# A change to a kernel

A Trainium2 kernel in Tile. Each change is traced through the code before it is run; then its result is given, and at the end why.

## The inputs

From the reference program:

~~~python
D_MODEL = 2048
BATCH = 1
SEQ = 256
DEPTH = 1
DEC_BATCH = 1
DEC_SEQ = 1024
PAST_LEN = 128
N_MEM = 256
D_MIX = D_MODEL
EPS = 1e-6
SSD_WIDTH = D_MIX // 2
SSD_HEAD_DIM = 64
SSD_HEADS = SSD_WIDTH // SSD_HEAD_DIM
SSD_GROUPS = 2
SSD_STATE = 128
SSD_CHUNK = 128
D_CONV = 5
CONV_CH = SSD_WIDTH + 2 * SSD_GROUPS * SSD_STATE
DT_MIN = 1e-3
DT_MAX = 1e-1
ATT_WIDTH = D_MIX // 4
ATT_HEAD_DIM = 64
ATT_HEADS = ATT_WIDTH // ATT_HEAD_DIM
ATT_KV_HEADS = 2
WINDOW = 128
BLOCK = 128
MEM_WIDTH = D_MIX - SSD_WIDTH - ATT_WIDTH
MEM_HEADS = 4
MEM_HEAD_DIM = MEM_WIDTH // MEM_HEADS
IN_SIZES = (CONV_CH, SSD_WIDTH, 2 * SSD_HEADS,
            ATT_HEADS * ATT_HEAD_DIM, ATT_KV_HEADS * ATT_HEAD_DIM, ATT_KV_HEADS * ATT_HEAD_DIM, ATT_WIDTH,
            MEM_WIDTH, MEM_WIDTH)
D_IN = sum(IN_SIZES)
kernel_name = 'hymba_bidir_ssd_swa_mem_encoder'
_drawn_inputs = setup_inputs
def setup_inputs(seed: int = 0) -> dict:
    key = jax.random.key(seed)
    ks = jax.random.split(key, 24)
    f32 = jnp.float32
    def nrm(k, shape, scale):
        return jax.random.normal(k, shape, f32) * scale
    u = jax.random.uniform(ks[8], (DEPTH, 2, SSD_HEADS), f32)
    dt0 = jnp.exp(u * (math.log(DT_MAX) - math.log(DT_MIN)) + math.log(DT_MIN))
    return {
        'x_prompt': nrm(ks[0], (BATCH, SEQ, D_MODEL), 1.0),
        'x_sample': nrm(ks[1], (DEC_BATCH, DEC_SEQ, D_MODEL), 1.0),
        'mem_prompt': nrm(ks[2], (BATCH, N_MEM, D_MODEL), 1.0),
        'mem_sample': nrm(ks[3], (DEC_BATCH, N_MEM, D_MODEL), 1.0),
        'norm_g': 1.0 + nrm(ks[4], (DEPTH, D_MODEL), 0.02),
        'w_in': nrm(ks[5], (DEPTH, D_MODEL, D_IN), D_MODEL ** -0.5),
        'conv_w': nrm(ks[6], (DEPTH, D_CONV, CONV_CH), D_CONV ** -0.5),
        'conv_b': nrm(ks[7], (DEPTH, CONV_CH), 0.02),
        'dt_bias': dt0 + jnp.log(-jnp.expm1(-dt0)),
        'a_log': jnp.log(jax.random.uniform(ks[9], (DEPTH, 2, SSD_HEADS), f32, minval=1.0, maxval=16.0)),
        'd_skip': 1.0 + nrm(ks[10], (DEPTH, SSD_HEADS), 0.02),
        'ssd_norm_g': 1.0 + nrm(ks[11], (DEPTH, SSD_WIDTH), 0.02),
        'q_norm_g': 1.0 + nrm(ks[12], (DEPTH, ATT_HEAD_DIM), 0.02),
        'k_norm_g': 1.0 + nrm(ks[13], (DEPTH, ATT_HEAD_DIM), 0.02),
        'sink': nrm(ks[14], (DEPTH, ATT_HEADS), 0.5),
        'mem_norm_g': 1.0 + nrm(ks[15], (DEPTH, D_MODEL), 0.02),
        'w_mem_kv': nrm(ks[16], (DEPTH, D_MODEL, 2 * MEM_WIDTH), D_MODEL ** -0.5),
        'mq_norm_g': 1.0 + nrm(ks[17], (DEPTH, MEM_HEAD_DIM), 0.02),
        'mk_norm_g': 1.0 + nrm(ks[18], (DEPTH, MEM_HEAD_DIM), 0.02),
        'w_out': nrm(ks[19], (DEPTH, D_MIX, D_MODEL), D_MIX ** -0.5),
    }
def setup_inputs(seed=0):
    import zlib
    import numpy as np
    out = dict(_drawn_inputs(seed))
    spreads = {}
    factors = {'norm_g': 3.399,
     'conv_b': 2.924,
     'd_skip': 8.0,
     'ssd_norm_g': 4.785,
     'q_norm_g': 8.0,
     'k_norm_g': 8.0,
     'sink': 8.0,
     'mem_norm_g': 8.0,
     'mq_norm_g': 8.0,
     'mk_norm_g': 8.0}
    for name, (base, spread) in spreads.items():
        noise = np.random.default_rng([zlib.crc32(name.encode()), seed]).standard_normal(out[name].shape)
        drawn = base * np.exp(spread * noise) if base else spread * noise
        out[name] = __import__('jax').numpy.asarray(drawn.astype(out[name].dtype))
    for name, factor in factors.items():
        out[name] = (out[name] * factor).astype(out[name].dtype)
    return out
~~~

## The kernel

This version passes the check below. Parts that the changes do not touch are left out, as marked.

~~~python
import math
from collections import deque
from contextlib import ExitStack
import concourse.bass as bass
import concourse.tile as tile
from concourse import mybir
from concourse.masks import make_identity
from concourse._compat import with_exitstack
F32 = mybir.dt.float32
F32R = mybir.dt.float32r
BF16 = mybir.dt.bfloat16
I32 = mybir.dt.int32
# ... lines 13 to 16 left out
P = 128
D = 2048
KT = D // P
NT = 10
NS = 8
EPS = 1e-6
HP = (30, 100, 100)
MR = ((1.75, 0), (1.75, 0))
# ... lines 25 to 31 stand in the diff
UNITS = (0, 4, 1, 5, 2, 6, 7, 3, 8, 9)
C_X, C_Z, C_DT, C_Q, C_K, C_V, C_ZA, C_MQ, C_ZM = 0, 1536, 2560, 2592, 3104, 3232, 3360, 3872, 4384
R_G, R_MG, R_SG, R_CB, R_CW, R_N = 0, 16, 32, 40, 52, 112
@with_exitstack
def hymba_encoder_kernel(
    ctx: ExitStack,
    tc: tile.TileContext,
    x_prompt, x_sample, mem_prompt, mem_sample, dt_bias, a_log, d_skip, q_norm_g, k_norm_g, sink,
    mq_norm_g, mk_norm_g, x_turned, mem_turned, w_in_laid, w_in_pairs, w_mem_laid, w_out_laid, w_out_pairs, vecs,
    y_first, y_turned,
):
    nc = tc.nc
    V, A, G, T, S = nc.vector, nc.scalar, nc.gpsimd, nc.tensor, nc.sync
# ... lines 45 to 49 left out
    cp = ctx.enter_context(tc.tile_pool(name="cp", bufs=1))
    xp = ctx.enter_context(tc.tile_pool(name="xp", bufs=1))
    wp = ctx.enter_context(tc.tile_pool(name="wp", bufs=3))
    rp = ctx.enter_context(tc.tile_pool(name="rp", bufs=2))
    ev = ctx.enter_context(tc.tile_pool(name="ev", bufs=2))
    sm = ctx.enter_context(tc.tile_pool(name="sm", bufs=2))
    early, beside = ExitStack(), ExitStack()
    fin = early.enter_context(tc.tile_pool(name="early", bufs=1))
    acc = ctx.enter_context(tc.tile_pool(name="acc", bufs=5, space=bass.MemoryType.PSUM))
    mix = ctx.enter_context(tc.tile_pool(name="mix", bufs=3, space=bass.MemoryType.PSUM))
    dr = ctx.enter_context(tc.tile_pool(name="dr", bufs=1, space=bass.MemoryType.DRAM))
# ... lines 61 to 78 left out
    carry = const([P, 12, 4], "carry")
    def dram(shape, name):
        return dr.tile(shape, F32, tag=name, name=name)
    xbc_d = dram([12, P, NT * P], "xbc_d")
    z_d = [[dram([P, 512], f"z{c}_{t}") for t in range(NT)] for c in range(2)]
    zT_d = [[dram([P, 4, 640], f"zT{c}_{g}") for g in range(2)] for c in range(2)]
    q_d = [dram([P, 512], f"q_{t}") for t in range(NT)]
    mq_d = [dram([P, 512], f"mq_{t}") for t in range(NT)]
    k_d = [dram([P, P], f"k_{t}") for t in range(NT)]
    oT_d = [[dram([P, 4, 640], f"oT{c}_{g}") for g in range(2)] for c in range(4)]
# ... lines 89 to 94 left out
    def rsqrt(dst, src, scale, n):
        G.tensor_scalar(out=dst, in0=src, scalar1=scale, scalar2=EPS, op0=ALU.mult, op1=ALU.add)
# ... lines 97 to 101 left out
    lanes = (deque(), deque())
    turn = [0]
    done = set()
    def queue(lane, fn, ts):
        for t in ts:
            lanes[lane].append(((fn.__name__, t), fn(t)))
    marks = []
    def step(lane):
        name, gen = lane[0]
        try:
            with ExitStack() as st:
                for ins in marks:
                    st.enter_context(tc.issue_after(ins))
                next(gen)
        except StopIteration:
            lane.popleft()
            done.add(name)
    owed = [0.0, 0.0]
    def pump(rates):
        for i in range(2):
            owed[i] = owed[i] + rates[i] if lanes[i] else 0.0
        while max(owed) >= 1:
# ... lines 124 to 128 left out
    def need(fn, ts):
        for t in ts:
            while (fn.__name__, t) not in done:
                step(next(x for x in lanes if any(nm == (fn.__name__, t) for nm, _ in x)))
    cur = {}
    pend, loaded = deque(), deque()
# ... lines 135 to 138 left out
    def fill_direct(q, j, src, gain=None, n=640, norm=False):
# ... lines 140 to 159 left out
    def w_laid(src, n):
        def load(k, raw):
            S.dma_start(raw, src[k])
# ... lines 163 to 167 left out
    def w_in_rows(name):
        return w_laid(laid_in(name), W_AT[name][1])
# ... lines 170 to 175 left out
    def block_tok(w, nt, evac, before_last=None, feats=range(KT), places=range(KT)):
        load, n = w
        ps = [acc.tile([P, 512], F32, tag="acc", name="acc") for _ in range(nt)]
        hls = {}
        for k in range(KT):
            raw = wp.tile([P, 512], F32, tag="wraw", name="wraw", bufs=RB)
            load(feats[k], raw[:, :n])
            with tc.high_priority(offset=HP[2]):
                h = wp.tile([P, 512], F32R, tag="wh", name="wh", bufs=WB)
                l = wp.tile([P, 512], F32R, tag="wl", name="wl", bufs=WB)
                wsplit(raw[:, :n], h[:, :n], l[:, :n])
            hls[k] = h, l
            if k == KT - 2:
                continue
            if k == KT - 1 and before_last is not None:
                before_last(k)
            for t in range(nt):
                for k_ in ((k - 1, k) if k == KT - 1 else (k,)):
                    q, m = divmod(places[k_], 4)
                    h, l = hls[k_]
                    sh = cur["H", q][:, m, t * P:(t + 1) * P]
                    sl = cur["L", q][:, m, t * P:(t + 1) * P]
                    T.matmul(ps[t][:, :n], sh, h[:, :n], start=(k_ == 0), stop=False)
                    T.matmul(ps[t][:, :n], sh, l[:, :n], start=False, stop=False)
                    T.matmul(ps[t][:, :n], sl, h[:, :n], start=False, stop=(k_ == KT - 1))
                if k == KT - 1:
                    with tc.high_priority(offset=HP[0]):
                        evac(t, ps[t])
            if k == KT - 1:
                yield k - 1
            yield k
    def block_feat(name, evac):
        ps = [[acc.tile([P, 512], F32, tag="acc", name="acc") for _ in range(2)] for _ in range(2)]
        src = laid_in(name)
        hls = {}
        for kk in range(KT // 2):
            raw = wp.tile([P, 512], F32, tag="wraw", name="wraw", bufs=RB)
            S.dma_start(raw, src[kk])
            with tc.high_priority(offset=HP[2]):
                h = wp.tile([P, 2, 256], F32R, tag="wh", name="wh", bufs=WB)
                l = wp.tile([P, 2, 256], F32R, tag="wl", name="wl", bufs=WB)
                wsplit(raw, h.rearrange("p a c -> p (a c)"), l.rearrange("p a c -> p (a c)"))
            hls[kk] = h, l
            if kk == KT // 2 - 2:
                continue
            tail = kk == KT // 2 - 1
            for kks in ([(kk - 1, kk)] if tail else [(kk,)]):
                for f in range(2):
                    for k in [2 * x + j for x in kks for j in range(2)]:
                        q, m = divmod(k, 4)
                        sh, sl = [x[:, k % 2, f * P:(f + 1) * P] for x in hls[k // 2]]
                        for half in range(2):
                            c = slice(half * 320, half * 320 + 320)
                            o = ps[f][half][:, :320]
                            T.matmul(o, sh, cur["H", q][:, m, c], start=(k == 0), stop=False)
                            T.matmul(o, sh, cur["L", q][:, m, c], start=False, stop=False)
                            T.matmul(o, sl, cur["H", q][:, m, c], start=False, stop=(k == KT - 1))
                    if tail and f == 0:
                        with tc.high_priority(offset=HP[1]):
                            evac(0, ps[0])
            for k in range(2 * kks[0], 2 * kk + 2):
                yield k
        with tc.high_priority(offset=HP[1]):
            evac(1, ps[1])
    def ev_gate(c, base):
        def f(i, ps):
            z = ev.tile([P, 512], F32, tag="evt" if i % 2 else "evu", name="zs")
            A.activation(z, ps, AF.Tanh, scale=0.5)
            V.scalar_tensor_tensor(out=z, in0=z, scalar=1.0, in1=ps, op0=ALU.add, op1=ALU.mult)
            S.dma_start(z_d[c][base + i], z)
        return f
    def ev_gateT(c, grp, f0):
        def f(fc, ps):
            z = ev.tile([P, 640], F32, tag="evu", name="zs")
            for b in range(2):
                zb, p = z[:, b * 320:b * 320 + 320], ps[b][:, :320]
                A.activation(zb, p, AF.Tanh, scale=0.5)
                V.scalar_tensor_tensor(out=zb, in0=zb, scalar=1.0, in1=p, op0=ALU.add, op1=ALU.mult)
            S.dma_start(zT_d[c][grp][:, f0 + fc, :], z)
        return f
    def ev_raw(dst, base):
        def f(i, ps):
            z = ev.tile([P, 512], F32, tag="evt" if i % 2 else "evu", name="qs")
            A.activation(z, ps, AF.Copy)
            S.dma_start(dst[base + i], z)
        return f
    def ev_dtkv(base):
        def f(i, ps):
            t = base + i
            r = ev.tile([P, P], F32, tag="evt" if i % 2 else "evu", name="kraw")
            A.activation(r, ps[:, 32:160], AF.Copy)
            S.dma_start(k_d[t], r)
# ... lines 268 to 298 stand in the diff
            V.tensor_copy(u[:, 0:4], carry[:, fc, :])
            V.memset(u[:, 388:392], 0.0)
            V.memset(u[:, 648:650], 0.0)
# ... lines 302 to 309 stand in the diff
            if t in (0, 3):
                yt = rp.tile([P, 640], F32, tag="ch", name="yt", bufs=CH)[:, :512]
            else:
                yt = ev.tile([P, 512], F32, tag="evt" if t == 2 else "evu", name="yt")
            S.dma_start(yt, xrow(t)[:, c0:c0 + 512])
            V.tensor_add(yt, ps, yt)
            S.dma_start(y_first[t * P:(t + 1) * P, c0:c0 + 512], yt)
# ... lines 317 to 319 left out
    def ev_mk(i, ps):
        kr = ev.tile([P, 512], F32, tag="evt" if i % 2 else "evu", name="mkr")
        A.activation(kr, ps, AF.Copy)
        S.dma_start(mr_d[i], kr)
    def ev_mv(i, ps):
        o = ev.tile([P, 512], F32, tag="evt" if i % 2 else "evu", name="mvo")
        A.activation(o, ps, AF.Copy)
        S.dma_start(mv_d[:, i, :], o)
# ... lines 328 to 333 stand in the diff
        rm = rx[:, 10 + i:11 + i]
        A.activation(sq, kr, AF.Square, scale=rm)
        V.reduce_sum(out=ss, in_=hv(sq, 4), axis=AX.X)
        r = sm.tile([P, 4], F32, tag="s4", name="r", bufs=4)
        rsqrt(r, ss, 1.0 / P, 4)
        yield
        yield
        V.scalar_tensor_tensor(out=hv(kr, 4), in0=hv(kr, 4), scalar=rm, in1=hb(r, 4, P), op0=ALU.mult, op1=ALU.mult)
        V.tensor_mul(hv(kr, 4), hv(kr, 4), gm.unsqueeze(1).broadcast_to([P, 4, P]))
# ... lines 343 to 356 left out
    def mem_values(b):
# ... lines 358 to 360 left out
        for a in range(2):
            V.tensor_scalar(out=mv[:, a, :], in0=mv[:, a, :], scalar1=rx[:, 10 + 2 * b + a:11 + 2 * b + a],
                            scalar2=None, op0=ALU.mult)
        yield
    def mem_swap(_):
# ... lines 366 to 372 left out
    def k_prep(t):
# ... lines 374 to 379 left out
        V.reduce_sum(out=ss, in_=hv(sq, 2), axis=AX.X)
# ... lines 381 to 385 left out
        V.tensor_mul(r3, r3, gq.unsqueeze(1).broadcast_to([P, 2, 64]))
# ... lines 387 to 406 left out
    def dt_prep(t0):
        grp = t0 // 5
# ... lines 409 to 416 left out
        V.scalar_tensor_tensor(out=e, in0=x, scalar=-1.0, in1=x, op0=ALU.mult, op1=ALU.min)
        A.activation(e, e, AF.Exp)
        V.tensor_scalar(out=s, in0=e, scalar1=2.0, scalar2=None, op0=ALU.add)
        V.reciprocal(out=s, in_=s)
        V.tensor_mul(s, s, e)
        V.tensor_mul(w, s, s)
        V.tensor_scalar(out=e, in0=w, scalar1=1.0 / 17, scalar2=None, op0=ALU.mult)
        for c in (15, 13, 11, 9, 7, 5, 3):
            V.scalar_tensor_tensor(out=e, in0=e, scalar=1.0 / c, in1=w, op0=ALU.add, op1=ALU.mult)
        V.scalar_tensor_tensor(out=e, in0=e, scalar=1.0, in1=s, op0=ALU.add, op1=ALU.mult)
        V.tensor_scalar(out=e, in0=e, scalar1=2.0, scalar2=None, op0=ALU.mult)
        V.scalar_tensor_tensor(out=x, in0=x, scalar=0.0, in1=e, op0=ALU.max, op1=ALU.add)
        yield
        da = e
        V.tensor_mul(t5(da), dt_all[:, ts, :], aneg.unsqueeze(1).broadcast_to([P, 5, 32]))
        yield
        V.tensor_scalar(out=w, in0=x, scalar1=1e-30, scalar2=None, op0=ALU.max)
        V.tensor_scalar(out=l, in0=w.bitcast(I32), scalar1=math.log(2.0) / 2 ** 23, scalar2=-126.957 * math.log(2.0),
                        op0=ALU.mult, op1=ALU.add)
# ... lines 436 to 448 left out
        for _ in range(2):
# ... lines 450 to 471 left out
    def attn(t):
# ... lines 473 to 478 left out
        grp, ti = divmod(t, 5)
# ... lines 480 to 486 left out
        V.reduce_sum(out=ss, in_=hv(sq), axis=AX.X)
        r = sm.tile([P, 8], F32, tag="s8", name="qr", bufs=4)
        rsqrt(r, ss, 1.0 / 64, 8)
        for _ in range(3):
# ... lines 491 to 513 left out
        def scores(rr):
            lg = mp.tile([P, 2, 384], F32, tag="lg", name="lg", bufs=2)
            for kv in range(2):
                h = 4 * kv + rr
                ps = psum("psc")
                st = qT[kv][:, rr * P:(rr + 1) * P]
# ... lines 520 to 585 left out
    def mem_attn(t):
        grp, ti = divmod(t, 5)
# ... lines 588 to 594 left out
        V.reduce_sum(out=ss, in_=hv(sq, 4), axis=AX.X)
# ... lines 596 to 613 left out
        def scores(hp):
# ... lines 615 to 627 left out
            for j in range(2):
                A.activation(pr[:, j * 256:(j + 1) * 256], ps[:, j * 256:(j + 1) * 256], AF.Exp,
                             bias=m[:, j:j + 1], accum_out=den[:, j:j + 1])
# ... lines 631 to 673 left out
    def ssd_up(t):
        first = t in (0, NS)
        last = t in (NS - 1, NT - 1)
        tok = slice(t * P, (t + 1) * P)
# ... lines 678 to 684 left out
        for _ in range(6 if t == 0 else 8 if t == 4 else 3):
# ... lines 686 to 700 left out
        V.reduce_sum(out=cbd, in_=cd2, axis=AX.X)
# ... lines 702 to 730 left out
        for g in range(2):
# ... lines 732 to 765 left out
            if not first:
# ... lines 767 to 771 left out
                st = wb("st")
# ... lines 773 to 837 left out
    def norm_ssd():
        if "y" in last_y:
            t, ys, rs = last_y.pop("y")
# ... lines 841 to 852 left out
    def ssd_down(t):
        first = t in (0, NS)
        last = t in (NS - 1, NT - 1)
        tok = slice(t * P, (t + 1) * P)
# ... lines 857 to 861 left out
        for g in range(2):
# ... lines 863 to 867 left out
            st = None
            if not first:
                st = state[:, c] if last else wb("st2")
# ... lines 871 to 877 left out
        for g in range(2):
            c = slice(g * 512, (g + 1) * 512)
            y, z, st = ld[g]
            if not last:
# ... lines 882 to 887 left out
            A.activation(z, y, AF.Square, scale=0.5, accum_out=ss[:, g:g + 1])
            if not first and not last:
                V.tensor_mul(hv(state[:, c]), hv(state[:, c]), hb(cd_all[:, t, 16 + 8 * g:24 + 8 * g], 8, 64))
                V.tensor_add(state[:, c], state[:, c], st)
# ... lines 892 to 895 left out
        rs = sm.tile([P, 2], F32, tag="s2", name="yrs", bufs=4)
        rsqrt(rs, ss, 1.0 / 512, 2)
        G.tensor_scalar(out=rs, in0=rs, scalar1=0.5, scalar2=None, op0=ALU.mult)
        last_y["y"] = t, [x[0] for x in ld], rs
        yield
        if first:
            for _ in range(3):
# ... lines 903 to 910 left out
    raw, sums, rows = {}, {}, {}
    def seven_load(k):
        q, j = divmod(k, 4)
        raw[k] = [rp.tile([P, 640], F32, tag="ch", name=n, bufs=CH) for n in ("ra", "rb_")]
        S.dma_start(raw[k][0], oT_d[q][1][:, j, :])
        S.dma_start(raw[k][1], oT_d[2 + q][1][:, j, :])
    def seven_sums(k):
        a, b = raw[k]
        A.activation(b, b, AF.Copy, scale=vec[:, R_SG + k:R_SG + k + 1])
        a, b = hv(a, 2), hv(b, 2)
        t, u = sums[k] = [fin.tile([P, 2, 320], F32, tag="tt", name="tt", bufs=4) for _ in range(2)]
# ... lines 922 to 924 left out
    def in_two(k, c, src):
        h, l = [x[:, c] for x in rows[k]]
        A.activation(h, src, AF.Copy)
        V.tensor_sub(l, src, h.bitcast(F32))
    def seven_rows(k):
        if k < 4:
            rows[k] = [fin.tile([P, 7, 320], F32R, tag=f"{n}{k}", name=n, bufs=1) for n in ("rH", "rL")]
        else:
            rows[k] = [xp.tile([P, 8, 320], F32R, tag=f"x{n}{k - 4}", name=f"r{n}") for n in "HL"]
        a, b = raw.pop(k)
# ... lines 935 to 939 left out
    for k in range(8):
        at = 2 * k - 5 if k < 4 else 4 * k - 13 if k < 7 else 13
        end = 16 if k == 7 else at
        for j, f, args in ((at - 2, seven_load, ()), (at, seven_sums, ()), (end, seven_rows, ()),
                           (end + 1, seven_split, (0,)), (end + 2, seven_split, (1,))):
            plan.setdefault(j, []).append((f, k) + args)
    def beside_step(j):
        with ExitStack() as st:
            for ins in marks:
                st.enter_context(tc.issue_after(ins))
            for f, *args in sorted(plan.get(j, ()), key=lambda x: (x[0] is seven_load, x[1])):
                f(*args)
    def ev_pair(u):
        r0, r1 = [ev.tile([P, 2, 320], F32, tag=n, name="yr") for n in ("evt", "evu")]
# ... lines 954 to 957 left out
        def add(out, ps, x):
            V.tensor_tensor(out=out, in0=ps, in1=x, op=ALU.add)
        def f(p, ps):
            if p == 1:
                A.activation(w[:, 0], ps, AF.Copy)
                add(r0[:, 0], ps, r0[:, 0])
            elif p == 2:
                add(r0[:, 0], ps, r0[:, 0])
            elif p == 6:
                add(w[:, 0], ps, w[:, 0])
            elif p == 5:
                add(w[:, 1], ps, w[:, 0])
                add(r0[:, 1], w[:, 1], r0[:, 1])
                add(r1, w, r1)
            elif p == 3:
                add(r0[:, 1], ps, r0[:, 1])
                S.dma_start(hv(y_turned[rows_[0], :], 2), r0)
            elif p == 7:
                add(r1, ps.unsqueeze(1).broadcast_to([P, 2, 320]), r1)
                S.dma_start(y_turned[rows_[1], 320:], r1[:, 1])
            else:
                add(r1[:, 0], ps, r1[:, 0])
                S.dma_start(y_turned[rows_[1], :320], r1[:, 0])
        return f
    ahead = []
# ... lines 983 to 989 stand in the diff
            w11, w12, w22, w21 = [raw[:, i * P:(i + 1) * P] for i in range(4)]
            s1, s2, s4 = [sums[:, i * P:(i + 1) * P] for i in range(3)]
            for o, x, y, op in ((s1, w21, w22, ALU.add), (w21, w11, w21, ALU.subtract),
                                (s2, s1, w11, ALU.subtract), (s4, w12, s2, ALU.subtract)):
                G.tensor_tensor(out=o, in0=x, in1=y, op=op)
        ahead.append((raw, sums))
    def block_pair(src, u, rows_of, begin, lead=1):
# ... lines 997 to 999 left out
        for k in range(8):
            weight_sums(src, 8 * u + k + lead)
            with tc.high_priority(offset=HP[2]):
                raw, sums = ahead.pop(0)
                h = [wp.tile([P, 512], F32R, tag="wh", name="wh", bufs=WB),
                     fin.tile([P, 384], F32R, tag="sh", name="sh", bufs=3)]
                l = [wp.tile([P, 512], F32R, tag="wl", name="wl", bufs=WB),
                     fin.tile([P, 384], F32R, tag="sl", name="sl", bufs=3)]
                wsplit(raw, h[0], l[0])
                wsplit(sums, h[1], l[1])
            parts[k] = h, l
            if k == 2:
                evac = begin(u)
# ... lines 1013 to 1015 left out
            for p, (i, m, c) in seven.items():
# ... lines 1017 to 1022 left out
                if k == 7:
                    with tc.high_priority(offset=HP[2]):
                        evac(p, ps[p])
# ... lines 1026 to 1034 left out
    def p_load(k):
        raw[k] = [rp.tile([P, 640], F32, tag="ch", name=n, bufs=CH) for n in ("ra", "rb_")]
        for i in range(2):
            r = k + 8 * i
            S.dma_start(raw[k][i], x_turned[0, r * P:(r + 1) * P, :])
    def p_fill(k):
        for i, x in enumerate(raw[k]):
# ... lines 1042 to 1045 left out
            V.scalar_tensor_tensor(out=x, in0=x, scalar=vec[:, g_:g_ + 1], in1=rbc, op0=ALU.mult, op1=ALU.mult)
# ... lines 1047 to 1049 left out
    def p_sums(k):
        a, b = [hv(x, 2) for x in raw[k]]
# ... lines 1052 to 1054 left out
    def p_split(k):
        tt[k] = h, l = [fin.tile([P, 4, 320], F32R, tag=f"{n}{k}", name=n) for n in ("tH", "tL")]
        for i, x in enumerate(raw.pop(k)):
            c = slice(2 * i, 2 * i + 2)
            A.activation(h[:, c], hv(x, 2), AF.Copy)
            V.tensor_sub(l[:, c], hv(x, 2), h[:, c].bitcast(F32))
    p_plan = {}
    for k in range(8):
        at = (9, 12, 15, 17, 20, 22, 25, 27)[k]
        sums_at = (at + 1, 32, 34)[max(0, k - 5)]
        for j, f in ((at - 2, p_load), (at, p_fill), (sums_at, p_sums), (sums_at + 1, p_split)):
            p_plan.setdefault(j, []).append((f, k))
# ... lines 1067 to 1080 stand in the diff
            if kind is None:
                tiles = [rp.tile([P, 650], F32, tag="ch", name="u", bufs=CH) for _ in range(2)]
            else:
                tiles = [ev.tile([P, 650], F32, tag="evu", name="r") for _ in range(2)]
            r0, r1 = [hv(x[:, o:o + 640], 2) for x in tiles]
            w = None
            def f(p, ps):
                nonlocal w
                if p == 1:
                    w = fin.tile([P, 2, 320], F32, tag="xst", name="yu")
                    A.activation(w[:, 0], ps, AF.Copy)
                elif p == 2:
                    V.tensor_add(r0[:, 0], ps, w[:, 0])
                elif p == 6:
                    V.tensor_add(w[:, 0], ps, w[:, 0])
                elif p == 5:
# ... lines 1097 to 1133 stand in the diff
        pieces, s4 = {}, None
        for g in range(0, n, group):
            m = min(group, n - g)
            for i in range(m + ahead):
                if i >= ahead:
                    t, c = divmod(g + i - ahead, 4)
# ... lines 1140 to 1143 left out
                    if c == 3:
                        r = rx[:, tiles[t][1]:tiles[t][1] + 1]
                        V.reduce_sum(out=r, in_=s4, axis=AX.X)
                        rsqrt(r, r, 1.0 / D, 1)
                if i < m:
                    t, c = divmod(g + i, 4)
                    pieces[g + i] = place(i)
                    with tc.issue_after(last_load[0].ins):
                        S.dma_start(pieces[g + i], tiles[t][0][:, c * 512:c * 512 + 512])
                yield
    def x_stats(grp):
        if grp == 0:
            yield from stats([(xrow(t), t) for t in range(5)],
                             lambda i: ev.tile([P, 512], F32, tag="evt" if i % 2 else "evu", name="xst"))
        else:
            yield from stats([(xrow(t), t) for t in (8, 9)],
                             lambda i: mp.tile([P, 512], F32, tag="xs" if i % 2 else "ya", name="xst", bufs=2))
    def stage_stats():
        yield from stats([(mrow(i), 10 + i) for i in range(4)] + [(xrow(t), t) for t in (5, 6, 7)],
                         lambda i: fin.tile([P, 512], F32, tag="xst", name="sst"), ahead=1, group=3)
    def run(gen, rates, after=None, hold=0, lag=2, extra=None):
        for k in gen:
            if after is not None and k % 4 == 3:
                pend.extend(after(k // 4))
            if hold:
                for _ in range(2 if k < KT - 4 else 0):
                    if pend:
                        u = pend.popleft()()
                        next(u)
                        next(u)
            else:
                if loaded and (len(loaded) == lag or not pend or k >= KT - 4):
                    next(loaded.popleft())
                if pend and k < KT - 4:
                    loaded.append(pend.popleft()())
                    next(loaded[-1])
            if k >= hold:
                pump(rates)
            if extra is not None:
                extra(k)
    def part(fn, *a, **kw):
        return lambda: fn(*a, **kw)
    def x_rows(grp):
        yield
        yield
        for o, n in ((0, 4), (4, 1)):
            ps = psum("prx")
            for i in range(n):
                t = 5 * grp + o + i
# ... lines 1193 to 1195 left out
    def refill_x(grp):
        def f(q):
            need(x_rows, [grp])
            return [part(fill_direct, q, j, x_turned[grp, (4 * q + j) * P:(4 * q + j + 1) * P, :],
                         gain=vec[:, R_G + 4 * q + j:R_G + 4 * q + j + 1], norm=True) for j in range(4)]
        return f
    def refill_o(grp):
        def f(q):
            need((attn, mem_attn, ssd_down, ssd_down)[q], range(grp * 5, grp * 5 + 5))
            return [part(fill_direct, q, j, oT_d[q][grp][:, j, :],
                         gain=None if q < 2 else vec[:, R_SG + 4 * (q - 2) + j:R_SG + 4 * (q - 2) + j + 1])
                    for j in range(4)]
        return f
    def refill_mem(q):
        return [part(fill_direct, (0, 2, 1, 3)[q], j, mem_turned[(4 * q + j) * P:(4 * q + j + 1) * P, :],
                     gain=vec[:, R_MG + 4 * q + j:R_MG + 4 * q + j + 1], n=512) for j in range(4)]
    def distances(_):
# ... lines 1213 to 1218 left out
        V.scalar_tensor_tensor(out=dist, in0=dist, scalar=-1.0, in1=dist, op0=ALU.mult, op1=ALU.min)
        G.affine_select(out=dist, in_=dist, compare_op=ALU.is_ge, fill=NEG, base=0,
                        pattern=[[1, 384]], channel_multiplier=-1)
        G.affine_select(out=dist, in_=dist, compare_op=ALU.is_ge, fill=NEG, base=256,
                        pattern=[[-1, 384]], channel_multiplier=1)
        yield
        yield
        V.tensor_copy(ndist, dist)
# ... lines 1227 to 1237 stand in the diff
        yield
        A.activation(aneg, aneg, AF.Exp)
        V.tensor_scalar(out=aneg, in0=aneg, scalar1=-1.0, scalar2=None, op0=ALU.mult)
        yield
    vec = const([P, R_N], "vec")
    A.dma_start(vec, vecs)
    warm = sm.tile([P, 1], F32, tag="warm", name="warm", bufs=1)
    A.activation(warm, one, AF.Exp)
    zero = ev.tile([P, 256], F32, tag="evt", name="zero")
    V.memset(zero, 0.0)
    for _ in range(5):
        T.matmul(psum("warm")[:, :256], zero[:, :P], zero, start=True, stop=True)
    first = refill_mem(0)
    for _ in first[0]():
        pass
    w_mk = w_mem_rows(0)
    pend.extend(first[1:] + [u for q in range(1, 4) for u in refill_mem(q)])
    queue(0, x_stats, [0])
    queue(0, x_rows, [0])
    run(block_tok(w_mk, 4, ev_mk, places=TURNED), MR[0], hold=8)
    V.tensor_scalar(out=vec[:, R_CB:], in0=vec[:, R_CB:], scalar1=0.5, scalar2=None, op0=ALU.mult)
# ... lines 1259 to 1266 stand in the diff
    squares = stage_stats()
    owe = 0.0
    for u, unit in enumerate(units):
# ... lines 1270 to 1279 stand in the diff
    cl = beside.enter_context(tc.tile_pool(name="cl", bufs=1))
    mp = beside.enter_context(tc.tile_pool(name="mp", bufs=2))
    upper = lconst([P, P], "upper")
    G.affine_select(out=upper, in_=ones, compare_op=ALU.is_ge, fill=0.0, base=0,
                    pattern=[[1, P]], channel_multiplier=-1)
    kT = lconst([P, 2, 7 * P], "kT", F32R)
# ... lines 1286 to 1297 left out
    gq, gm = lconst([P, 64], "gq"), state[:, :P]
    dskip, sinkb = lconst([P, 16], "dskip"), lconst([P, 8], "sinkb")
    dtb, aneg = lconst([P, 32], "dtb"), lconst([P, 32], "aneg")
    queue(0, vectors, [0])
    queue(0, distances, [0])
    queue(0, mk_prep, range(4))
    queue(0, mem_values, [0])
# ... lines 1305 to 1334 stand in the diff
    tok("z1", w_in_rows("z1"), ev_gate(1, 5), grp=1)
    queue(1, ssd_down, range(7, -1, -1))
    queue(1, ssd_up, range(8, 10))
    queue(1, ssd_down, range(9, 7, -1))
    tok("mq", w_in_rows("mq"), ev_raw(mq_d, 5), grp=1)
    gate("zm", 1, refill_o(0))
    queue(0, mem_attn, range(5, 8))
    queue(0, mem_swap, [0])
    queue(0, mem_values, [1])
    queue(0, mem_attn, range(8, 10))
    for c in range(2):
        tok("o", w_out_rows(c), ev_out(c * 512), grp=1)
    for c in range(2, 4):
        j0 = 16 * (c - 3)
        for k in block_tok(w_out_rows(c), 5, ev_out(c * 512), before_last=lambda _: beside_step(j0 + 14)):
            if j0 + k == -7:
                for x in lanes:
                    while x:
                        step(x)
                beside.close()
                fin = ctx.enter_context(tc.tile_pool(name="fin", bufs=2))
            if j0 + k < -7:
                pump(RATES[1]["o"])
            if k != 14:
                beside_step(j0 + k)
    weight_sums(w_out_pairs, 0)
# ... lines 1361 to 1364 left out
def _blocks():
    import numpy as np
    r = np.arange
    out = [("kv", np.r_[C_DT:C_DT + 32, C_K:C_K + 256], True)]
    out += [(n, r(c, c + 512), True) for n, c in (("q", C_Q), ("mq", C_MQ), ("z0", C_Z), ("z1", C_Z + 512))]
# ... lines 1370 to 1378 left out
_INS = ['x_prompt', 'x_sample', 'mem_prompt', 'mem_sample', 'dt_bias', 'a_log', 'd_skip', 'q_norm_g', 'k_norm_g',
        'sink', 'mq_norm_g', 'mk_norm_g', 'x_turned', 'mem_turned', 'w_in_laid', 'w_in_pairs', 'w_mem_laid', 'w_out_laid',
        'w_out_pairs', 'vecs']
_OUTS = [((640, 2048), 'float32'), ((2048, 640), 'float32')]
def kernel(**inputs):
# ... lines 1384 to 1392 left out
    inputs['w_in_laid'] = _np.concatenate([
        (w[:, c] if tok_ else w[:, c].reshape(8, 2, P, 256).transpose(0, 2, 1, 3)).ravel() for _, c, tok_ in _blocks()])
    at = {n: c for n, c, _ in _blocks()}
    c = _np.concatenate([at[('za0', 'za1', 'zm0', 'zm1', 'x0', 'x1', 'x2', 'x3', 'x4', 'x5')[i]] for i in UNITS])
    p = w[:, c].reshape(2, 8, P, 10, 2, P)
    inputs['w_in_pairs'] = _np.stack([p[0, :, :, :, 0], p[1, :, :, :, 0], p[1, :, :, :, 1], p[0, :, :, :, 1]]).transpose(3, 1, 2, 0, 4).reshape(10, 8, P, 512)
# ... lines 1399 to 1408 left out
    for name in _INS:
        a = _np.ascontiguousarray(inputs[name])
        arrays[f"in_{name}_dram"] = a
        args.append(nc.dram_tensor(f"in_{name}_dram", a.shape, _mybir.dt.from_np(a.dtype), kind="ExternalInput").ap())
    for i, (shape, dtype) in enumerate(_OUTS):
        dt = _mybir.dt.from_np(_np.dtype(dtype))
        args.append(nc.dram_tensor(f"out_{i}_dram", shape, dt, kind="ExternalOutput").ap())
# ... lines 1416 to 1420 left out
~~~

## The check

Each version is built for the chip and then run in the instruction-level simulator with its race detector on. The run must end, and the outputs must be finite and agree with the reference within bounds. A version can fail by a data race, a semaphore race, a deadlock, NaN or inf, wrong values, a read of memory that it has not written, or a refusal by the build. The simulator fills memory that was never written with NaN and refuses most reads of bytes that still belong to an earlier tile. Tile gives a tile its slot at its first write; tiles of one tag take their slots in the order in which the code first writes them, while other ready work may be reordered; a deadlock over slots is found when the kernel is built.

## Change 1, to the kernel above

~~~diff
--- before.py
+++ after.py
@@ -25,7 +25,7 @@
 SCR = 1024
 CH, WB, RB, WA, WBB = 4, 3, 4, 5, 4
 RBB = 3
-RATES = ({'kv': (2.2, 1.3), 'mq': (2.4, 1.6), 'z0': (2.2, 1.7), 'z1': (2.2, 1.7)},
+RATES = ({'kv': (2.0, 1.0), 'mq': (2.4, 1.6), 'z0': (2.2, 1.7), 'z1': (2.2, 1.7)},
          {'kv': (1.2, 1.5), 'x': (1.75, 1.85), 'q': (1.6, 2.5), 'za': (1.6, 2.5), 'z0': (1.55, 2.6),
           'z1': (1.55, 2.65), 'mq': (1.55, 2.8), 'zm': (1.55, 2.85), 'o': (1.95, 1.9)})
 NEG = -1e30
@@ -268,31 +268,43 @@
             V.tensor_add(dt_all[:, t, :], ps[:, :32], dtb)
             V.tensor_copy(v_all[:, i + (2 if base else 0), :], ps[:, 160:288])
         return f
+    left = deque()
+    def some_left():
+        with ExitStack() as st:
+            for ins in marks:
+                st.enter_context(tc.issue_after(ins))
+            left.popleft()()
     def conv_work(grp, fc, u):
         n = 646 if grp else 638
         cw = [vec[:, R_CW + k * 12 + fc:R_CW + k * 12 + fc + 1] for k in range(5)]
-        c, th = [ev.tile([P, 650], F32, tag="evt", name=m) for m in ("c", "tc")]
+        c = []
+        def first_tap():
+            if grp == 0:
+                V.memset(u[:, :2], 0.0)
+                V.tensor_copy(carry[:, fc, :], u[:, 638:642])
+            c.append(ev.tile([P, 650], F32, tag="evt", name="c")[:, :n])
+            A.activation(c[0], u[:, :n], AF.Identity, scale=cw[0], bias=vec[:, R_CB + fc:R_CB + fc + 1])
         def tap(k):
-            V.scalar_tensor_tensor(out=c[:, :n], in0=u[:, k:k + n], scalar=cw[k], in1=c[:, :n],
-                                   op0=ALU.mult, op1=ALU.add)
-        def one_():
-            A.activation(c[:, :n], u[:, :n], AF.Identity, scale=cw[0], bias=vec[:, R_CB + fc:R_CB + fc + 1])
-            tap(1)
-            tap(2)
-        def two():
-            tap(3)
-            tap(4)
-            A.activation(th[:, :n], c[:, :n], AF.Tanh)
-        def three():
-            V.scalar_tensor_tensor(out=th[:, :n], in0=th[:, :n], scalar=1.0, in1=c[:, :n],
-                                   op0=ALU.add, op1=ALU.mult)
+            V.scalar_tensor_tensor(out=c[0], in0=u[:, k:k + n], scalar=cw[k], in1=c[0], op0=ALU.mult, op1=ALU.add)
+        def silu():
+            A.activation(u[:, :n], c[0], AF.Tanh)
+        def last():
+            V.scalar_tensor_tensor(out=u[:, :n], in0=u[:, :n], scalar=1.0, in1=c[0], op0=ALU.add, op1=ALU.mult)
             if grp == 0:
-                S.dma_start(xbc_d[fc, :, 0:638], th[:, :638])
+                S.dma_start(xbc_d[fc, :, 0:638], u[:, :638])
             else:
-                S.dma_start(xbc_d[fc, :, 638:1024], th[:, :386])
-                S.dma_start(xbc_d[fc, :, 1024:1280], th[:, 390:646])
-        return one_, two, three
+                S.dma_start(xbc_d[fc, :, 638:1024], u[:, :386])
+                S.dma_start(xbc_d[fc, :, 1024:1280], u[:, 390:646])
+        return [first_tap] + [lambda k=k: tap(k) for k in range(1, 5)] + [silu, last]
+    def conv_two(a, b):
+        def both(f, g):
+            def h():
+                f()
+                g()
+            return h
+        return a[:4] + [both(a[4], b[0]), both(a[5], b[1]), a[6]] + b[2:]
     def ev_conv(grp, f0):
+        us = []
         def f(fc, ps):
             fc = f0 + fc
             u = ev.tile([P, 650], F32, tag="evu", name="u")
@@ -302,8 +314,9 @@
             A.activation(u[:, 4:324], ps[0][:, :320], AF.Copy)
             A.activation(u[:, 324:388], ps[1][:, :64], AF.Copy)
             A.activation(u[:, 392:648], ps[1][:, 64:320], AF.Copy)
-            for w in conv_work(grp, fc, u):
-                w()
+            us.append(u)
+            if len(us) == 2:
+                left.extend(conv_two(*[conv_work(grp, f0 + i, us[i]) for i in range(2)]))
         return f
     def ev_out(c0):
         def f(t, ps):
@@ -328,6 +341,7 @@
     def mk_prep(i):
         kr = w2("mkr")
         S.dma_start(kr, mr_d[i])
+        yield
         yield
         ss = sm.tile([P, 4], F32, tag="s4", name="ss", bufs=4)
         sq = w2("sq")
@@ -983,7 +997,10 @@
     def weight_sums(src, i):
         if i >= 8 * src.shape[0]:
             return
-        raw = wp.tile([P, 512], F32, tag="wraw", name="wraw", bufs=RB)
+        if i == 0 and src is w_in_pairs:
+            raw = fin.tile([P, 512], F32, tag="xst", name="wraw0")
+        else:
+            raw = wp.tile([P, 512], F32, tag="wraw", name="wraw", bufs=RB)
         S.dma_start(raw, src[i // 8, i % 8])
         with tc.high_priority(offset=HP[2]):
             sums = fin.tile([P, 384], F32, tag="ws", name="ws", bufs=3)
@@ -1067,14 +1084,13 @@
     def p_step(j):
         if j == 9:
             need(x_rows, [0])
-        if j in (28, 30):
-            weight_sums(w_in_pairs, j // 2 - 14)
+        if j in (27, 29):
+            weight_sums(w_in_pairs, (j - 27) // 2)
         with ExitStack() as st:
             for ins in marks:
                 st.enter_context(tc.issue_after(ins))
             for f, k in sorted(p_plan.get(j, ()), key=lambda x: ((p_split, p_sums, p_fill, p_load).index(x[0]), x[1])):
                 f(k)
-    left = deque()
     def ev_seven(kind, f0):
         work, o = (conv_left, 2) if kind is None else (gate_left, 0)
         def begin(u):
@@ -1097,37 +1113,25 @@
                     V.tensor_add(w[:, 1], ps, w[:, 0])
                 elif p == 3:
                     V.tensor_add(r0[:, 1], ps, w[:, 1])
-                    left.extend(work(kind, f0, tiles[0]))
                 elif p == 7:
                     V.tensor_tensor(out=r1, in0=ps.unsqueeze(1).broadcast_to([P, 2, 320]), in1=w, op=ALU.add)
                 else:
                     V.tensor_add(r1[:, 0], ps, r1[:, 0])
-                    left.extend(work(kind, f0 + 1, tiles[1]))
+                    left.extend(work(kind, f0, tiles))
             return f
         return begin
-    def conv_left(_, fc, x):
-        def zero_():
-            V.memset(x[:, :2], 0.0)
-            V.tensor_copy(carry[:, fc, :], x[:, 638:642])
-            ws = conv_work(0, fc, x)
-            ws[0]()
-            left_.extend(ws[1:])
-        left_ = deque()
-        return zero_, lambda: left_.popleft()(), lambda: left_.popleft()()
-    def gate_left(c, f, x):
+    def conv_left(_, f0, us):
+        return conv_two(*[conv_work(0, f0 + i, us[i]) for i in range(2)])
+    def gate_left(c, f0, rs):
         th = []
-        def one_():
-            th.append(ev.tile([P, 640], F32, tag="evt", name="th"))
-            A.activation(th[0], x[:, :640], AF.Tanh, scale=0.5)
-        def two():
-            V.scalar_tensor_tensor(out=th[0], in0=th[0], scalar=1.0, in1=x[:, :640], op0=ALU.add, op1=ALU.mult)
-            S.dma_start(zT_d[c][0][:, f, :], th[0])
-        return one_, two
-    def some_left():
-        with ExitStack() as st:
-            for ins in marks:
-                st.enter_context(tc.issue_after(ins))
-            left.popleft()()
+        def tanhs():
+            for r in rs:
+                th.append(ev.tile([P, 640], F32, tag="evt", name="th"))
+                A.activation(th[-1], r[:, :640], AF.Tanh, scale=0.5)
+        def last(i):
+            V.scalar_tensor_tensor(out=th[i], in0=th[i], scalar=1.0, in1=rs[i][:, :640], op0=ALU.add, op1=ALU.mult)
+            S.dma_start(zT_d[c][0][:, f0 + i, :], th[i])
+        return [tanhs, lambda: last(0), lambda: last(1)]
     def stats(tiles, place, ahead=4, group=None):
         n = 4 * len(tiles)
         group = group or n
@@ -1227,11 +1231,12 @@
         yield
     def vectors(_):
         gk, gmk = w2("gk")[:, :64], w2("gmk")[:, :P]
-        for t, a in ((gq, q_norm_g[0]), (gk, k_norm_g[0]), (gm, mq_norm_g[0]), (gmk, mk_norm_g[0]),
-                     (dskip, d_skip[0]), (sinkb, sink[0]), (dtb, dt_bias.rearrange("o a h -> (o a h)")),
-                     (aneg, a_log.rearrange("o a h -> (o a h)"))):
+        for t, a in ((dtb, dt_bias.rearrange("o a h -> (o a h)")), (gm, mq_norm_g[0]), (gmk, mk_norm_g[0]),
+                     (gq, q_norm_g[0]), (gk, k_norm_g[0]), (aneg, a_log.rearrange("o a h -> (o a h)")),
+                     (dskip, d_skip[0]), (sinkb, sink[0])):
             S.dma_start(t, a.partition_broadcast(P))
-        for _ in range(6):
+            yield
+        for _ in range(4):
             yield
         V.scalar_tensor_tensor(out=gq, in0=gq, scalar=64 ** -0.5, in1=gk, op0=ALU.mult, op1=ALU.mult)
         V.scalar_tensor_tensor(out=gm, in0=gm, scalar=P ** -0.5, in1=gmk, op0=ALU.mult, op1=ALU.mult)
@@ -1259,8 +1264,8 @@
     run(block_tok(w_mem_rows(1), 4, ev_mv, places=TURNED), MR[1], extra=p_step)
     def tok(name, w, evac, after=None, grp=0):
         run(block_tok(w, 5, evac), RATES[grp][name], after)
-    def feat(name, b, evac, grp, after=None):
-        run(block_feat(f"{name}{b}", evac), [r / 2 for r in RATES[grp][name]], after, lag=3)
+    def feat(name, b, evac, grp, after=None, extra=None):
+        run(block_feat(f"{name}{b}", evac), [r / 2 for r in RATES[grp][name]], after, lag=3, extra=extra)
     run(block_tok(w_in_rows("q"), 5, ev_raw(q_d, 0), feats=PAIRED, places=PAIRED), (0, 0),
         extra=lambda k: p_step(16 + k))
     units = [(i // 2, i % 2 * 2) if i < 4 else (None, 2 * (i - 4)) for i in UNITS]
@@ -1270,10 +1275,11 @@
         for k in block_pair(w_in_pairs, u, rows_in, ev_seven(*unit), lead=2):
             if k in (0, 2, 4, 5):
                 next(squares, None)
-            owe = owe + 0.75 if left else 0.0
-            if owe >= 1:
+            owe = owe + 1.15 if left else 0.0
+            while owe >= 1:
                 owe -= 1
-                some_left()
+                if left:
+                    some_left()
             if u == 0:
                 p_step(32 + k)
     early.close()
@@ -1305,30 +1311,41 @@
     queue(1, x_stats, [1])
     queue(1, x_rows, [1])
     w_kv = w_in_rows("kv")
-    run(block_tok(w_kv, 5, ev_dtkv(0), before_last=lambda _: need(vectors, [0])), RATES[0]["kv"], hold=3,
+    run(block_tok(w_kv, 5, ev_dtkv(0), before_last=lambda _: need(vectors, [0])), RATES[0]["kv"], hold=5,
         extra=lambda k: some_left() if left else None)
     queue(0, k_prep, range(5))
     queue(0, attn, range(4))
     queue(1, dt_prep, [0])
-    queue(1, ssd_up, range(4))
-    tok("mq", w_in_rows("mq"), ev_raw(mq_d, 0))
+    def when_done(n, then):
+        told = []
+        def f(k):
+            for _ in range(n):
+                if left:
+                    some_left()
+            if not left and not told:
+                told.append(then())
+        return f
+    run(block_tok(w_in_rows("mq"), 5, ev_raw(mq_d, 0)), RATES[0]["mq"],
+        extra=when_done(1, lambda: queue(1, ssd_up, range(4))))
     queue(0, mem_attn, range(5))
     tok("z0", w_in_rows("z0"), ev_gate(0, 0))
     tok("z1", w_in_rows("z1"), ev_gate(1, 0), refill_x(1))
-    for b in range(6):
-        feat("x", b, ev_conv(1, 2 * b), 1)
-    queue(1, ssd_up, [4])
+    def one_left(k):
+        if left:
+            some_left()
+    for b in range(5):
+        feat("x", b, ev_conv(1, 2 * b), 1, extra=one_left)
     need(attn, range(4))
     kv_shift()
-    tok("kv", w_kv, ev_dtkv(5), grp=1)
+    run(block_tok(w_kv, 5, ev_dtkv(5)), RATES[1]["kv"], extra=one_left)
+    queue(0, k_prep, range(5, 10))
+    queue(0, attn, [4])
+    queue(1, dt_prep, [5])
+    feat("x", 5, ev_conv(1, 10), 1, extra=one_left)
     def gate(name, c, after=None):
         for b in range(2):
             feat(name, b, ev_gateT(c, 1, 2 * b), 1, after if b else None)
-    queue(0, k_prep, range(5, 10))
-    queue(0, attn, [4])
-    queue(1, dt_prep, [5])
-    queue(1, ssd_up, range(5, 8))
-    tok("q", w_in_rows("q"), ev_raw(q_d, 5), grp=1)
+    run(block_tok(w_in_rows("q"), 5, ev_raw(q_d, 5)), RATES[1]["q"], extra=when_done(2, lambda: queue(1, ssd_up, range(4, 8))))
     gate("za", 0)
     queue(0, attn, range(5, 10))
     tok("z0", w_in_rows("z0"), ev_gate(0, 5), grp=1)
~~~

### Trace

1. Hunks in order.
   - RATES: the group-0 kv rates drop to (2.0, 1.0).
   - `conv_work` now returns seven items, drops the `th` tile and writes tanh back into `u`. `conv_two` merges two convolutions.
   - `ev_conv` pushes onto `left` instead of working at once (tags evu, evt).
   - `mk_prep` gains a yield.
   - `weight_sums`: piece 0 goes into fin tag "xst". `p_step` triggers move from 28/30 to 27/29.
   - `ev_seven`, `conv_left` and `gate_left` push once per unit, at p == 4.
   - `vectors`: the DMAs are reordered with yields between them.
   - The `owe` rate becomes 1.15 with a while loop.
   - Tail: `when_done`, `one_left`, x block 5 after the second kv, and ssd_up(4) queued with 5..7.

2. Arithmetic of the convolution. For group 1, `n = 646` and the taps read `u[:, k:k + n]`, so tap 4 ends at 650, the tile's width. `ev_conv` fills 0:4, 4:324, 324:388, 388:392, 392:648 and 648:650, so all 650 columns are written. For group 0, `n = 638` and tap 4 ends at 642. `r0` covers 2..641 and `V.memset(u[:, :2], 0.0)` covers 0..1. `silu` overwrites `u[:, :n]` only after tap 4. In `conv_two`, `both(a[5], b[1])` pairs work on different tiles. The group-0 carry copy reads 638:642 in `first_tap`, and `silu` writes only 0:638. Values are unchanged.

3. Count of `conv_two`: `a[:4]` is 4, two `both` plus `a[6]` is 3, and `b[2:]` is 5. That gives 12 items. The second conv's c tile is first written at item 5, so the pair holds two evt slots, which equals bufs=2.

4. Is `u` (evu, two slots) still owed work when the next x block's evacuation writes a new `u`? `block_feat` yields 12 times for kk 0..5, `continue`s at kk 6, and calls `evac(0)` at kk 7 before yields 12..15. `evac(1)` follows the last yield and pushes 12 items. In the next block `one_left` runs on yields 0..11, exactly 12 items, and only then does `evac(0)` come. Every reader of the old u and c therefore precedes the new first write in code order. No cycle arises.

5. Block x4 to kv. Items are pushed after x4's last yield. `block_tok` yields 0..13 before the k == 15 evacuation, so 14 turns cover 12 items. The `r` tiles (evt/evu) come after. Block x5 to q: `when_done(2)` empties 12 items by k=5, and then ssd_up(4..7) is queued, after the `xbc_d` writes have been issued. That order is what a DRAM read-after-write needs, because the DMA page of the Trainium skill says DMAs on one engine are not ordered by the queue; Tile orders them by tile access only if the write was traced first.

6. Pair units: does 1.15 per yield keep up? The yield lines are hidden; eight per unit is assumed from `range(8)` and `p_step(32 + k)`, not read. Take eight yields and the evacuation before yield 7.
   - u0 (gate): 3 items finish.
   - u1 (conv): on eight yields, 12 pushed, 9 done, 3 left, owe .2.
   - u2 (gate): 6 all done. u3 and u4 repeat this.
   - u5: 3 left, owe .2.
   - u6 (conv): 15, 9 done, 6 left, owe .4.
   - u7 (gate): 9 all done, owe .6.
   - u8: 9 done, 3 left, owe .8.
   - u9: 15, one done at its last yield, 14 left.

   The "ch" tag has CH=4 slots, two per conv unit. u8 reuses the slots of u5, whose last item is done during u7. u9 reuses those of u6, done during u8. Gate tiles on evu: u2's evacuation follows u0's items. Each reuse comes after the readers.

7. Those 14 items enter the group-0 kv block. The `extra` runs once per yield, and 14 yields precede the evacuation at k == 15, so the last item is traced just before `r` takes evt/evu. If the hidden yield order left one more, `r` at i=3 could wait for a VectorE op that depends on nothing in that evacuation. That would delay, not close a cycle. `when_done(1)` then finds `left` empty in the mq block and queues ssd_up(0..3).

8. `early.close()` while items remain: do they touch fin? They use u in rp "ch", c in ev, and `vec` and `carry` in constants. Only `w` in `ev_seven` is fin, and it is used inside the evacuations. Closed.

9. The piece-0 tile on fin "xst", one slot. It is written at j=27. Its last reader is `wsplit(raw, h[0], l[0])` in `block_pair` at k=0, traced before that iteration's yield, while `next(squares, None)` writes "xst" only after it. `yu` comes at k=7. Its width of 512 fits under yu's 640, so no growth. Tag "ws" has 3 slots: pieces 0, 1 and 2, and piece 3 after the k=0 split. "wraw" now carries one long-lived tile fewer. Whether `p_fill` or `p_sums` uses "xst" is not printed.

10. `left.extend` at p == 4 only. If p == 3 or 7 came later in `seven`, its write is still traced before any item, since items run at yields and the printed evacuations are all in the k == 7 pass. `gate_left` keeps f0 and f0 + 1 with matching tiles.

11. `vectors`: dtb is read by `ev_dtkv` at evacuation, and `before_last` calls `need(vectors, [0])`. `gm` is read by `mk_prep`, later in the same lane, and a lane finishes its first generator before the next. The fewer trailing yields alter only timing, as does the extra yield in `mk_prep`.

12. Order in lane 1: dt_prep(5) now precedes ssd_up(4). Could it overwrite group-0 values? `cd_all[:, t, ...]` is indexed by t, and ssd_down(4..0) read group-0 values after dt_prep(5) in both versions. Anything that only ssd_up reads sits in unprinted lines. Moving kv before x5 leaves `cur` alone, `need(attn, range(4))` and `kv_shift()` still precede it, and k_prep(5..9) follows it. `refill_o(0)` still finds ssd_down queued.

13. Weighing. The riskiest new access is the deferred `u`/`c` work against two-slot evu/evt tags, closed by 12 items against the 12 yields ahead of `evac(0)` and 14 against 14 in kv. What remains is the unprinted dt_prep buffers and the yield order in `block_pair`. The forecast is a pass.

Verdict before the run: it passes the check (chance of passing: 79 in 100).

### Result

The version passed the check. It also gave the right result on a Trainium2 chip.

## Why change 1 passed

A near version produced NaN or inf:

~~~text
NonfiniteError: xbc_d_98 has 16384 nan elements, 25%
~~~

From that version to this one:

~~~diff
--- before.py
+++ after.py
@@ -1317,6 +1317,15 @@
     queue(0, attn, range(4))
     queue(1, dt_prep, [0])
-    queue(1, ssd_up, range(4))
-    tok("mq", w_in_rows("mq"), ev_raw(mq_d, 0))
+    def when_done(n, then):
+        told = []
+        def f(k):
+            for _ in range(n):
+                if left:
+                    some_left()
+            if not left and not told:
+                told.append(then())
+        return f
+    run(block_tok(w_in_rows("mq"), 5, ev_raw(mq_d, 0)), RATES[0]["mq"],
+        extra=when_done(1, lambda: queue(1, ssd_up, range(4))))
     queue(0, mem_attn, range(5))
     tok("z0", w_in_rows("z0"), ev_gate(0, 0))
@@ -1334,14 +1343,8 @@
     queue(1, dt_prep, [5])
     feat("x", 5, ev_conv(1, 10), 1, extra=one_left)
-    def last_left(k):
-        for _ in range(2):
-            if left:
-                some_left()
-                if not left:
-                    queue(1, ssd_up, range(4, 8))
     def gate(name, c, after=None):
         for b in range(2):
             feat(name, b, ev_gateT(c, 1, 2 * b), 1, after if b else None)
-    run(block_tok(w_in_rows("q"), 5, ev_raw(q_d, 5)), RATES[1]["q"], extra=last_left)
+    run(block_tok(w_in_rows("q"), 5, ev_raw(q_d, 5)), RATES[1]["q"], extra=when_done(2, lambda: queue(1, ssd_up, range(4, 8))))
     gate("za", 0)
     queue(0, attn, range(5, 10))
~~~

The easiest place to break is a DRAM read traced before its write. `last` issues `S.dma_start(xbc_d[fc, :, 0:638], u[:, :638])`, and that item waits in `left`. `ssd_up` reads what the convolution stores, though its load lines are left out. Tile orders a read behind a write only when the write was traced first; this follows from its tracking by access history.

The passing code queues `ssd_up` for tiles 0 to 3 inside `when_done`, under `if not left and not told`. It therefore cannot be queued ahead of a store that is still pending; a backlog longer than the block's 16 turns would instead leave it unqueued.

The near version called `queue(1, ssd_up, range(4))` outright, then ran `tok("mq", ...)`, which drains nothing. Its message names `xbc_d_98` with 16384 NaN elements, 25%. 16384 is 128 by 128, one channel block of one 128-token tile; 25% of a load makes that load four blocks. The last pair unit is `UNITS` entry 9, so `f0 = 2 * (9 - 4) = 10`: channels 10 and 11. Likely channel 11's store was still in `left`, while channel 10's, the seventh of the 12 items, was already traced. The message gives the array, not the reader.

The trace in hindsight. The forecast was right, but part of the reasoning was not. Steps 6 and 7 rest on unprinted `block_pair` yields. Step 7's "Those 14 items enter the group-0 kv block" and "finds `left` empty in the mq block", if that means on entry, conflict with the near run. The kv block yields 16 times, 14 of them before the evacuation, so 14 items would have been gone before mq and no NaN would follow. One missing block of four implies 1 to 5 items remaining, so likely 17 to 21 entered. Step 6's "14 left", step 7's "the last item is traced just before `r` takes evt/evu" and step 13's "14 against 14 in kv" fall with it. The pass settles the slot reuse in kv and the unprinted `dt_prep` buffers for this check. Step 5 did state the deciding order, for group 1; `when_done` supplies it for group 0.

To carry over. When stores to DRAM are moved into a deferred work list, check that their readers are traced only after those stores, for example by queueing them behind a test that the list is empty, and do not rely on a count of drain turns that depends on unprinted yields.
